# A change to a kernel

A Trainium2 kernel in raw Bass. Each change is traced through the code before it is run; then its result is given, and at the end why.

## The inputs

From the reference program:

~~~python
D_MODEL = 1024
BATCH = 1
SEQ = 256
DEPTH = 2
GRID_W = 64
CTX_LEN = 256
CHUNK = 64
CONV_W = 5
EPS = 1e-6
MIN_LOWER = 1e-30
SSD_HEADS = 8
SSD_HEAD_DIM = 64
SSD_WIDTH = SSD_HEADS * SSD_HEAD_DIM
SSD_GROUPS = 2
SSD_STATE = 128
SSD_CONV_DIM = SSD_WIDTH + 2 * SSD_GROUPS * SSD_STATE
HGRN_HEADS = 4
HGRN_KEY_DIM = 64
HGRN_HEAD_DIM = 64
HGRN_KEY_WIDTH = HGRN_HEADS * HGRN_KEY_DIM
HGRN_WIDTH = HGRN_HEADS * HGRN_HEAD_DIM
GDN_HEADS = 4
GDN_KEY_DIM = 64
GDN_HEAD_DIM = 64
GDN_KEY_WIDTH = GDN_HEADS * GDN_KEY_DIM
GDN_WIDTH = GDN_HEADS * GDN_HEAD_DIM
GDN_CONV_DIM = 2 * GDN_KEY_WIDTH + GDN_WIDTH
MIX_WIDTH = SSD_WIDTH + HGRN_WIDTH + GDN_WIDTH
SSD_IN = SSD_WIDTH + SSD_CONV_DIM + 2 * SSD_HEADS
HGRN_IN = 3 * HGRN_KEY_WIDTH + 2 * HGRN_WIDTH
GDN_IN = GDN_CONV_DIM + 4 * GDN_HEADS + GDN_WIDTH
IN_COLS = SSD_IN + HGRN_IN + GDN_IN
N_EXPERTS = 64
TOP_K = 8
EXPERT_DIM = 256
SHARED_DIM = 256
ROUTED_SCALE = 2.5
EXPERT_BLOCK = 128
~~~

The reference program's inputs, by name, type and shape:

~~~text
x: float32 [1, 256, 1024]
c: float32 [1, 1024]
ctx: float32 [1, 256, 1024]
c_ctx: float32 [1024]
w_mod: float32 [2, 1024, 6144]
b_mod: float32 [2, 6144]
norm_mix: float32 [2, 1024]
w_in: float32 [2, 1024, 3872]
ssd_conv_w: float32 [2, 5, 1024]
ssd_conv_b: float32 [2, 1024]
ssd_dt_bias: float32 [2, 2, 8]
ssd_a_log: float32 [2, 2, 8]
ssd_d: float32 [2, 8]
ssd_norm: float32 [2, 512]
hgrn_lb: float32 [2, 256]
hgrn_norm: float32 [2, 64]
gdn_conv_w: float32 [2, 5, 768]
gdn_dt_bias: float32 [2, 2, 4]
gdn_a_log: float32 [2, 2, 4]
gdn_norm: float32 [2, 64]
w_out: float32 [2, 1024, 1024]
norm_ffn: float32 [2, 1024]
router_w: float32 [2, 1024, 64]
router_bias: float32 [2, 64]
exp_gate: float32 [2, 64, 1024, 256]
exp_up: float32 [2, 64, 1024, 256]
exp_down: float32 [2, 64, 256, 1024]
sh_gate: float32 [2, 1024, 256]
sh_up: float32 [2, 1024, 256]
sh_down: float32 [2, 256, 1024]
norm_final: float32 [1024]
~~~

## The kernel

This version passes the check below. Parts that the changes do not touch are left out, as marked.

~~~python
import math
from contextlib import ExitStack
import numpy as np
import concourse.bass as bass
from concourse import mybir
F32 = mybir.dt.float32
I32 = mybir.dt.int32
U32 = mybir.dt.uint32
ALU = mybir.AluOpType
ACT = mybir.ActivationFunctionType
AX = mybir.AxisListType
P = 128
DEPTH = 2
DM = 1024
KT = DM // P
CTX = 256
SEQ = 256
TOK = CTX + SEQ
NT = TOK // P
GRID_W = 64
ROWS = SEQ // GRID_W
TAPS = 5
HALF = TAPS // 2
EPS = 1e-6
HS, NG, NSTATE = 8, 2, 128
HH = 4
HD = 64
SW = HS * HD
HW = HH * HD
NDEC = HS + HH
SSD_IN = SW + SW + 2 * NG * NSTATE + 2 * HS
HGRN_IN = 5 * HW
GDN_IN = 3 * HW + 4 * HH + HW
COL_HGRN = SSD_IN
COL_GDN = SSD_IN + HGRN_IN
CT = 14
LEVELS = 7
NE, TOPK, ED = 64, 8, 256
ROUTED_SCALE = 2.5
CAP = TOK
NBLK = CAP // P
NSLOT = 4
BW = 256
RSIZE = 33700
NEG = -1e30
SKIP = 1 << 20
CPAD = CTX + 2 * HALF
RPAD = GRID_W + 2 * HALF
LINE = CPAD + ROWS * RPAD
CONV = LINE - 2 * HALF
IN_BLOCKS = (
    [("conv", SW + BW * i, i) for i in range(4)]
    + [("conv", COL_GDN + BW * i, 4 + i) for i in range(3)]
    + [("hq", COL_HGRN, 0), ("gate", 0, 0), ("gate", BW, 1),
       ("gate", COL_HGRN + 4 * HW, 2), ("gate", COL_GDN + 3 * HW + 4 * HH, 3)]
    + [("val", COL_HGRN + 3 * HW, 0), ("hf", COL_HGRN + HW, 0), ("hf", COL_HGRN + 2 * HW, 1)]
)
N_CONV = 7
N_IN = len(IN_BLOCKS)
MW = 512
N_MOD = 6 * DM // MW
N_OUT = DM // BW
RING = N_IN + N_OUT + 3
R_BMOD, R_NMIX, R_NFFN = 0, 48, 56
R_CWS, R_CBS, R_CWG = 64, 104, 112
N_PRM = 142
UB = (0, 4, 6)
PRM_DMAS = 12
NROW_DMAS = 3
OVER = (NBLK - 1) * NE
ORDER = ((0, 1, 2, 3), (1, 0, 3, 2))
UNITS = [(i, d, ORDER[d][i]) for i in range(NT) for d in range(2)]
SEEN = {}
for _n, (_i, _d, _c) in enumerate(UNITS):
    SEEN.setdefault(_c, _n)
def late(ap, w, d):
    half = slice(w // 2, w) if d == 0 else slice(0, w // 2)
    return ap.rearrange("p t (n w) -> p t n w", w=w)[:, :, :, half]
def early(ap, w, d):
    return late(ap, w, 1 - d)
def line_rows(ap):
    return ap[:, CPAD:CPAD + (ROWS - 1) * RPAD + RPAD].rearrange("p (r x) -> p r x", r=ROWS)[:, :, 0:GRID_W]
def build(nc, A, out, scratch):
    f_dram, acc_dram, acc_odd, tab_dram = scratch
    with ExitStack() as ctx:
        def sb(name, shape, dt=F32):
            return ctx.enter_context(nc.sbuf_tensor(name, shape, dt))
        def sem(name):
            return ctx.enter_context(nc.semaphore(name))
# ... lines 90 to 92 left out
        X = sb("X", [P, 2, DM])
        ring = sb("ring", [P, 2, KT, BW])
        ident = sb("ident", [P, P])
        tri = sb("tri", [P, 2, P])
        negm = sb("negm", [P, 2, P])
        triS = sb("triS", [P, P])
        ones = sb("ones", [P, P])
        bd = sb("bd", [P, P])
# ... lines 101 to 103 left out
        cst = sb("cst", [P, 4])
        condT = sb("condT", [P, 2, KT])
        stage = sb("stage", [P, 2, P])
        prm = sb("prm", [P, N_PRM])
        low = sb("low", [P, DEPTH, 2])
        lowv = sb("lowv", [P, 3, 2])
        mod = sb("mod", [P, 48, 2])
# ... lines 111 to 124 left out
        R = sb("R", [P, RSIZE])
        at = [0]
        def cut(*shape):
            n = math.prod(shape)
            v = R[:, at[0]:at[0] + n]
            at[0] += n
            if len(shape) == 2:
                v = v.rearrange("p (a b) -> p a b", a=shape[0])
            if len(shape) == 3:
                v = v.rearrange("p (a b c) -> p a b c", a=shape[0], b=shape[1])
            return v
        cv = cut(CT, TOK)
        hq = cut(2, TOK)
# ... lines 138 to 140 left out
        val = cut(NT, HW)
# ... lines 142 to 148 left out
        lnw = cut(TOK)
        lnx = cut(TOK)
        sqw = cut(2, TOK)
# ... lines 152 to 154 left out
        E = cut(NDEC, P)
        AT = cut(HH, P)
        NTm = cut(2, HH, P)
        W = cut(2, 4, P)
# ... lines 159 to 176 left out
        da = cut(NT, 2, NDEC)
# ... lines 178 to 190 left out
        wgu, wdn = [], []
# ... lines 192 to 229 left out
        ps = ctx.enter_context(nc.psum_tensor("ps", [P, 8, 512], F32))
        PER = {}
        def signal(name, per_layer=0):
            PER[name] = per_layer
            S[name] = sem(name)
        S = {}
# ... lines 236 to 238 left out
        U = len(UNITS)
# ... lines 240 to 274 left out
        def tk(c):
            return slice(c * P, (c + 1) * P)
        def bank(b, n=1):
            return ps[:, b:b + n, :].rearrange("p b f -> p (b f)")
        def bc(ap, *shape):
            return ap.to_broadcast([P, *shape])
        @block.sync
        def _(sp):
            def past():
                sp.sem_inc(S["past"], 1)
            def wait(name, n, l):
                sp.wait_ge(S[name], l * PER[name] + n)
                past()
            sp.dma_start(h[:, 0:2, :], A["ctx"][0].rearrange("(c p) f -> p c f", p=P)).then_inc(S["head_loaded"], 16)
            sp.dma_start(h[:, 2:4, :], A["x"][0].rearrange("(c p) f -> p c f", p=P)).then_inc(S["head_loaded"], 16)
            sp.dma_start(stage[0:KT, 0, :], A["c_ctx"].rearrange("(k p) -> k p", p=P)).then_inc(S["head_loaded"], 16)
            sp.dma_start(stage[KT:2 * KT, 0, :], A["c"].rearrange("o (k p) -> (o k) p", p=P)).then_inc(S["head_loaded"], 16)
            sp.dma_start(stage[0:4, 1, :], A["hgrn_lb"].rearrange("l (t p) -> (l t) p", p=P)).then_inc(S["head_loaded"], 16)
            with sp.Fori(0, DEPTH) as l:
                L1 = bass.ds(l, 1)
                wmod = A["w_mod"][L1].rearrange("o (k p) n -> p (o k) n", p=P)
                for s in range(NSLOT):
                    sp.dma_start(wgu[s][:, :, :], wmod[:, :, s * MW:(s + 1) * MW]).then_inc(S[f"w{s}"], 16)
                wait("h_ready", 1, l)
                def param(dst, src):
                    sp.dma_start(dst, src).then_inc(S["prm_loaded"], 16)
                param(stage[R_BMOD:R_BMOD + 48, 0, :], A["b_mod"][L1].rearrange("o (r p) -> (o r) p", p=P))
                param(stage[R_NMIX:R_NMIX + 8, 0, :], A["norm_mix"][L1].rearrange("o (r p) -> (o r) p", p=P))
                param(stage[R_NFFN:R_NFFN + 8, 0, :], A["norm_ffn"][L1].rearrange("o (r p) -> (o r) p", p=P))
                param(stage[0:40, 1, :], A["ssd_conv_w"][L1].rearrange("o j (t p) -> (o j t) p", p=P))
                param(stage[40:48, 1, :], A["ssd_conv_b"][L1].rearrange("o (t p) -> (o t) p", p=P))
                param(stage[48:78, 1, :], A["gdn_conv_w"][L1].rearrange("o j (t p) -> (o j t) p", p=P))
                param(dtb[:, :, 0:HS], A["ssd_dt_bias"][L1].to_broadcast([P, 2, HS]))
                param(dtb[:, :, HS:NDEC], A["gdn_dt_bias"][L1].to_broadcast([P, 2, HH]))
                param(alog[:, :, 0:HS], A["ssd_a_log"][L1].to_broadcast([P, 2, HS]))
                param(alog[:, :, HS:NDEC], A["gdn_a_log"][L1].to_broadcast([P, 2, HH]))
                param(dsk[:, :], A["ssd_d"][L1].to_broadcast([P, HS]))
                param(rbias[:, :], A["router_bias"][L1].to_broadcast([P, NE]))
                def ring_block(n, dst, src):
                    wait("ring_used", n + 1, l)
                    sp.dma_start(dst, src).then_inc(S[f"ring_full{n % 2}"], 16)
                with sp.Fori(1, N_MOD // NSLOT) as i:
                    for s in range(NSLOT):
                        sp.wait_ge(S["mod_used"], l * N_MOD + i * NSLOT + (s + 1 - NSLOT))
                        past()
                        sp.dma_start(wgu[s][:, :, :], wmod[:, :, bass.ds(i * (NSLOT * MW) + s * MW, MW)]).then_inc(S[f"w{s}"], 16)
                win = A["w_in"][L1].rearrange("o (k p) n -> p (o k) n", p=P)
                sp.dma_start(wsm[:, :, 0:16], win[:, :, 3 * SW:3 * SW + 16]).then_inc(S["small_loaded"], 16)
                sp.dma_start(wsm[:, :, 16:32], win[:, :, COL_GDN + 3 * HW:COL_GDN + 3 * HW + 16]).then_inc(S["small_loaded"], 16)
                for n, (_, col, _) in enumerate(IN_BLOCKS):
                    m = n
                    ring_block(m, ring[:, m % 2, :, :], win[:, :, col:col + BW])
                for c in range(NT):
                    sp.dma_start(acc_odd[tk(c), :].rearrange("p (a b) -> p a b", b=P),
                                 zero[:, :].unsqueeze(1).to_broadcast([P, KT, P])).then_inc(S["acc_zeroed"], 16)
                sp.dma_start(rw[:, :, :], A["router_w"][L1].rearrange("o (k p) n -> p (o k) n", p=P)).then_inc(S["rw_loaded"], 16)
                wout = A["w_out"][L1].rearrange("o (k p) n -> p (o k) n", p=P)
                for n in range(N_OUT):
                    m = N_IN + n
                    ring_block(m, ring[:, m % 2, :, :], wout[:, :, n * BW:(n + 1) * BW])
                    if n == 0:
                        wait("hgrn_done", U, l)
                        for q in range(1):
                            sp.dma_start(nrow[:, 0:SW], A["ssd_norm"][L1].to_broadcast([P, SW])).then_inc(S["nrow_loaded"], 16)
                            sp.dma_start(nrow[:, SW:SW + HD], A["hgrn_norm"][L1].to_broadcast([P, HD])).then_inc(S["nrow_loaded"], 16)
                            sp.dma_start(nrow[:, SW + HW:SW + HW + HD], A["gdn_norm"][L1].to_broadcast([P, HD])).then_inc(S["nrow_loaded"], 16)
                for n, name in enumerate(("sh_gate", "sh_up")):
                    m = N_IN + N_OUT + n
# ... lines 343 to 347 left out
                def expert(s, e):
                    one = bass.ds(e, 1)
                    sp.dma_start(wgu[s][:, :, 0:ED], gate_w[:, one].rearrange("p e k n -> p (e k) n")).then_inc(S[f"w{s}"], 16)
                    sp.dma_start(wgu[s][:, :, ED:2 * ED], up_w[:, one].rearrange("p e k n -> p (e k) n")).then_inc(S[f"w{s}"], 16)
                    sp.dma_start(wdn[s][:, :, :], down_w[:, one].rearrange("p e k n -> p (e k) n")).then_inc(S[f"w{s}"], 16)
                for s in range(NSLOT):
# ... lines 354 to 371 left out
                sp.sem_inc(S["past"], 1)
                over = sp.value_load(flagi[0:1, 0:1], min_val=0, max_val=1)
                with sp.If(over > 0):
                    with sp.Fori(1, NBLK) as b:
                        with sp.Fori(0, NE) as e:
# ... lines 377 to 380 left out
                            with sp.If(need > 0):
                                sp.dma_start(wgu[0][:, :, 0:ED], gate_w[:, one].rearrange("p e k n -> p (e k) n")).then_inc(S["ov_w"], 16)
                                sp.dma_start(wgu[0][:, :, ED:2 * ED], up_w[:, one].rearrange("p e k n -> p (e k) n")).then_inc(S["ov_w"], 16)
                                sp.dma_start(wdn[0][:, :, :], down_w[:, one].rearrange("p e k n -> p (e k) n")).then_inc(S["ov_w"], 16)
                                sp.dma_start(idxS[0][:, :], tab_dram[bass.ds(b * P, P), one, :].rearrange("p o t -> p (o t)")).then_inc(S["ov_tab"], 16)
                            with sp.Else():
                                sp.sem_inc(S["ov_w"], 48)
# ... lines 388 to 395 left out
                sp.dma_start(sums, acc_dram.rearrange("(c p) f -> p c f", p=P)).then_inc(S["even_loaded"], 16)
            sp.wait_ge(S["h_ready"], DEPTH + 1)
            sp.dma_start(grow[:, 0, :], A["norm_final"].rearrange("(o f) -> o f", o=1).to_broadcast([P, DM])).then_inc(S["head_loaded"], 16)
            for c in range(2):
# ... lines 400 to 403 left out
        def _(pool):
            G = nc.gpsimd
            def wait(name, n, l):
                pool.wait_ge(S[name], l * PER[name] + n)
                pool.sem_inc(S["past"], 1)
            def do(ins, name=None, n=1):
                if name:
                    ins.then_inc(S[name], n)
                pool.drain()
# ... lines 413 to 480 left out
                def gather(s, e):
                    pool.wait_ge(S["idx_in"], l * NE + e + 1)
                    pool.sem_inc(S["past"], 1)
                    def rows(n):
                        pool.indirect_dma_start(xg[s][0:n, :], None, f_dram, bass.IndirectOffsetOnAxis(idxG[s][0:n, 0:1].bitcast(U32), 0),
                                                bounds_check=TOK - 1, oob_is_err=False).then_inc(S[f"gathered{s}"], 16)
                    by_count(e, rows)
                def by_count(e, rows):
                    at_ = slice(e, e + 1) if isinstance(e, int) else bass.ds(e, 1)
                    wide = pool.value_load(more[0:1, at_], min_val=0, max_val=1)
                    with pool.If(wide > 0):
                        rows(P)
                    with pool.Else():
                        rows(HD)
# ... lines 495 to 500 left out
                            pool.sem_inc(S["past"], 1)
# ... lines 502 to 504 left out
                    pool.sem_inc(S["past"], 1)
                    if not (first and s < 2):
                        pool.wait_ge(S[f"scattered{s % 2}"], l * (8 * NE) + i * 32 + (s // 2) * 16)
                        pool.sem_inc(S["past"], 1)
                    def rows(n):
                        pool.indirect_dma_start((acc_dram, acc_odd)[s % 2], bass.IndirectOffsetOnAxis(idxS[s][0:n, 0:1].bitcast(U32), 0),
                                                oe[s % 2][0:n, :], None, bounds_check=TOK - 1, oob_is_err=False,
                                                compute_op=ALU.add).then_inc(S[f"scattered{s % 2}"], 16)
# ... lines 513 to 529 left out
                        pool.sem_inc(S["past"], 1)
# ... lines 531 to 539 left out
                            pool.sem_inc(S["past"], 1)
# ... lines 541 to 553 left out
        def _(act):
            C = nc.scalar
            def wait(name, n, l):
                act.wait_ge(S[name], l * PER[name] + n)
            def do(ins, name=None):
                if name:
                    ins.then_inc(S[name], 1)
                act.drain()
            def f(out_, in_, func, name=None, **kw):
                do(C.activation(out_, in_, func, **kw), name)
            act.wait_ge(S["const_pool"], 1)
            act.wait_ge(S["cond_ps"], 1)
            f(condT[:, :, :].rearrange("p a k -> p (a k)"), ps[:, 0, 0:2 * KT], ACT.Silu, "cond_sb")
            act.wait_ge(S["const_ready"], 2)
            f(low[:, :, :], low[:, :, :], ACT.Exp, "cond_sb")
            def norm_turn(q, l):
                wait("sumsq", q + 1, l)
                f(st[:, 4:8], st[:, 0:4], ACT.Ln, scale=1.0 / DM, bias=cst[:, 0:1])
                f(st[:, 8:12], st[:, 4:8], ACT.Exp, "rstd", scale=-0.5)
                for c in range(NT):
                    wait("xT_ps", q * NT + c + 1, l)
                    for k in range(KT // 2, KT):
                        ins = C.activation(featT[:, k, tk(c)], bank(4 + 2 * (c % 2), 2)[:, tk(k)], ACT.Identity,
                                           scale=amul[:, q, k, c // 2:c // 2 + 1], bias=mod[:, 24 * q + k, c // 2:c // 2 + 1])
                    do(ins, "feat_a")
            with act.Fori(0, DEPTH) as l:
                wait("h_ready", 1, l)
                with act.Fori(0, N_MOD // NSLOT) as i:
                    for s in range(NSLOT):
                        act.wait_ge(S["mod_used"], l * N_MOD + i * NSLOT + (s + 1))
                        f(X[0:2, s % 2, 0:MW], ps[0:2, 4 + s % 2, :], ACT.Identity, "mod_row")
                wait("mod_sb", 1, l)
                norm_turn(0, l)
                for n in range(N_CONV):
                    for half in range(2):
                        t = 2 * n + half
                        wait("conv_out", t + 1, l)
                        b = prm[:, R_CBS + t:R_CBS + t + 1] if t < 8 else cst[:, 3:4]
                        C.activation(cv[:, t, 0:CTX], cvo[:, half, 0:CTX], ACT.Silu, bias=b)
                        do(C.activation(cv[:, t, CTX:TOK].rearrange("p (r x) -> p r x", r=ROWS),
                                        line_rows(cvo[:, half, :]), ACT.Silu, bias=b), "silu_out")
                for n in range(N_CONV, N_IN):
                    kind, _, i = IN_BLOCKS[n]
                    b0 = UB[n % 3]
                    wait("u_ps", n + 1, l)
                    if kind == "hq":
                        f(hq[:, :, :], ps[:, b0:b0 + 2, :], ACT.Silu, "u_act")
                    elif kind == "gate":
                        f(gates[:, :, i * BW:(i + 1) * BW], bank(b0, 2).rearrange("p (c f) -> p c f", c=NT), ACT.Silu, "u_act")
                    elif kind == "val":
                        f(val[:, :, :], bank(b0, 2).rearrange("p (c f) -> p c f", c=NT), ACT.Identity, "u_act")
                    else:
                        f(logf[:, i, :, :], ps[:, b0:b0 + 2, :], ACT.Identity, "u_act")
                wait("sp_x", 1, l)
                f(nega[:, :, :], alog[:, :, :], ACT.Exp)
                f(beta[:, :, :, :], beta[:, :, :, :], ACT.Exp, scale=-1.0)
                f(spw[:, 1, :], spw[:, 0, :], ACT.Abs)
                f(spw[:, 1, :], spw[:, 1, :], ACT.Exp, scale=-1.0)
                f(spw[:, 2, :], spw[:, 1, :], ACT.Ln, "sp_exp", bias=ones[:, 0:1])
                wait("low_c", 1, l)
                f(lowv[:, 1, :], lowv[:, 1, :], ACT.Ln)
                f(lowv[:, 1, :], lowv[:, 1, :], ACT.Identity, "lowl", bias=cst[:, 2:3])
                f(hwt[:, :, :], logf[:, :, :, :].rearrange("p a b t -> p (a b) t"), ACT.Abs)
                f(hwt[:, :, :], hwt[:, :, :], ACT.Exp, scale=-1.0)
                f(hwt[:, :, :], hwt[:, :, :], ACT.Ln, "hg_b", bias=ones[:, 0:1])
                wait("hg_c", 1, l)
                f(hwt[:, :, :], hwx[:, :, :], ACT.Abs)
                f(hwt[:, :, :], hwt[:, :, :], ACT.Exp, scale=-1.0)
                f(hwt[:, :, :], hwt[:, :, :], ACT.Ln, "hg_d", bias=ones[:, 0:1])
                wait("hg_e", 1, l)
                f(hk[:, :, :, :].rearrange("p a b t -> p (a b) t"), hwt[:, :, :], ACT.Exp, "hg_f")
                wait("cum_dve", 1, l)
                f(eacs[:, :, :, :], acs[:, :, :, :], ACT.Exp)
                f(wend[:, :, :, :], wend[:, :, :, :], ACT.Exp)
                f(etot[:, :, :, :], etot[:, :, :, :], ACT.Exp, "cum_act")
                for t in range(4):
                    wait("l2_ps", t + 1, l)
                    f(lnw[:, :], ps[:, t % 2, :], ACT.Ln, bias=cst[:, 0:1])
                    if t:
                        wait("l2_done", t, l)
                    f(lnx[:, :], lnw[:, :], ACT.Exp, "l2_act", scale=-0.5, bias=cst[:, 1:2] if t < 2 else cst[:, 3:4])
                for c in range(NT):
                    wait("tok_ps", c + 1, l)
                    b0 = 4 * (c % 2)
                    C.activation(Btok[:, c, :], ps[:, b0 + 1, 0:HW], ACT.Identity)
                    do(C.activation(Ktok[:, c, :], ps[:, b0 + 1, HW:2 * HW], ACT.Identity), "tok_a")
                def levels_exp(u):
                    wait("b_ready", u + 1, l)
                    f(e7[:, :, :], e7[:, :, :], ACT.Abs)
                    f(e7[:, :, :], e7[:, :, :], ACT.Exp, scale=-1.0)
                    f(e1[:, :], e1[:, :], ACT.Exp, "hexp", scale=-1.0)
                levels_exp(0)
                for u in range(U):
# ... lines 647 to 653 left out
                    for j in range(1, LEVELS):
                        for hf in range(2):
                            wait("p_ps", 2 * (u * LEVELS + j) + hf + 1, l)
                            f(Pm[:, 2 * hf:2 * hf + 2, :].rearrange("p h t -> p (h t)"), ps[:, 1 + hf, 0:2 * P], ACT.Identity, "p_sb")
                        if j == 5:
# ... lines 659 to 679 left out
                def turned(e, b):
                    act.wait_ge(S["xt_ps"], e + 1)
                    do(C.activation(xgT[b][:, 0:4, :].rearrange("p k t -> p (k t)"), ps[:, 0, :], ACT.Identity), "xt_sb")
                def silu(e, b):
                    act.wait_ge(S["gu_ps"], e + 1)
                    f(sg[b].rearrange("p k t -> p (k t)"), ps[:, 2 + b, 0:ED], ACT.Silu, "gu_silu")
                def act_step(i, s, ahead):
                    e = l * NE + i * NSLOT + s
                    if ahead > 1:
                        silu(e + 1, (s + 1) % 2)
                    if ahead > 2:
                        turned(e + 2, s % 2)
                    act.wait_ge(S["idx_out"], e + 1)
                    if not (isinstance(i, int) and i == 0 and s < 2):
                        act.wait_ge(S[f"scattered{s % 2}"], l * (8 * NE) + i * 32 + (s // 2) * 16)
                    act.wait_ge(S["dn_ps"], e + 1)
                    f(oe[s % 2][:, 0:512], ps[:, 4 + 2 * (s % 2), :], ACT.Identity, "oe_act", scale=idxS[s][:, 1:2])
# ... lines 697 to 707 left out
                act.sem_inc(S["past"], 1)
# ... lines 709 to 723 left out
        def _(dve):
            V = nc.vector
            def wait(name, n, l):
                dve.wait_ge(S[name], l * PER[name] + n)
            def do(ins, name=None):
                if name:
                    ins.then_inc(S[name], 1)
                dve.drain()
            def tt(out_, a, b, op, name=None):
                do(V.tensor_tensor(out_, a, b, op), name)
            def ts(out_, a, s1, s2, op0, op1=None, name=None):
                do(V.tensor_scalar(out_, a, s1, s2, op0, *(() if op1 is None else (op1,))), name)
            def stt(out_, a, s_, b, op0, op1, name=None):
                do(V.scalar_tensor_tensor(out_, a, s_, b, op0, op1), name)
            def cp(out_, in_, name=None):
                do(V.tensor_copy(out_, in_), name)
            dve.wait_ge(S["const_pool"], 1)
# ... lines 741 to 749 left out
            dve.drain().then_inc(S["const_ready"], 1)
            dve.wait_ge(S["cond_ps"], 1)
            cp(low[:, :, :].rearrange("p l t -> p (l t)"), ps[:, 3, 0:4])
            tt(lowv[:, 0, :], low[:, 0, :], low[:, 1, :], ALU.max)
            tt(low[:, :, :], low[:, :, :], lowv[:, 0:1, :].to_broadcast([P, DEPTH, 2]), ALU.subtract, "const_ready")
            dve.wait_ge(S["cond_sb"], 2)
            tt(lowv[:, 0, :], low[:, 0, :], low[:, 1, :], ALU.add)
            do(V.reciprocal(lowv[:, 1, :], lowv[:, 0, :]))
# ... lines 758 to 761 left out
            dve.wait_ge(S["head_loaded"], 16 * 5)
            dve.drain().then_inc(S["h_ready"], 1)
            def norm_turn(q, l):
                for c in range(NT):
                    V.tensor_tensor_reduce(out=X[:, c % 2, :], in0=h[:, c, :], in1=h[:, c, :], scale=1.0, scalar=0.0,
                                           op0=ALU.mult, op1=ALU.add, accum_out=st[:, c:c + 1])
                    dve.drain()
                dve.drain().then_inc(S["sumsq"], 1)
                wait("rstd", q + 1, l)
                for c in range(NT):
                    if c >= 2:
                        wait("xT_ps", q * NT + c - 1, l)
                    ts(X[:, c % 2, :], h[:, c, :], st[:, 8 + c:9 + c], None, ALU.mult, name="xn")
                    if c >= 1:
                        turned(q, c - 1, l)
                turned(q, NT - 1, l)
            def turned(q, c, l):
                wait("xT_ps", q * NT + c + 1, l)
                for k in range(KT // 2):
                    ins = V.tensor_scalar(featT[:, k, tk(c)], bank(4 + 2 * (c % 2), 2)[:, tk(k)],
                                          amul[:, q, k, c // 2:c // 2 + 1], mod[:, 24 * q + k, c // 2:c // 2 + 1],
                                          ALU.mult, ALU.add)
                do(ins, "feat_d")
            with dve.Fori(0, DEPTH) as l:
                L1 = bass.ds(l, 1)
                wait("prm_ps", 1, l)
                cp(prm[:, :], ps[:, 1, 0:N_PRM])
                cp(lowv[:, 0, :], low[:, L1, :].rearrange("p o t -> p (o t)"))
                ts(lowv[:, 2, :], lowv[:, 0, :], -1.0, 1.0, ALU.mult, ALU.add)
                ts(lowv[:, 1, :], lowv[:, 0, :], 1e-30, float(2.0 ** 40), ALU.max, ALU.mult, "low_c")
                wait("mod_ps", 1, l)
                tt(mod[:, :, :], ps[:, 2, 0:96].rearrange("p (r j) -> p r j", j=2),
                   prm[:, R_BMOD:R_BMOD + 48].unsqueeze(2).to_broadcast([P, 48, 2]), ALU.add)
                for q in range(2):
                    ts(amul[:, q, :, :], mod[:, 24 * q + 8:24 * q + 16, :], 1.0, None, ALU.add)
                    tt(amul[:, q, :, :], amul[:, q, :, :],
                       prm[:, R_NMIX + 8 * q:R_NMIX + 8 * q + 8].unsqueeze(2).to_broadcast([P, KT, 2]), ALU.mult)
                dve.drain().then_inc(S["mod_sb"], 1)
# ... lines 800 to 840 left out
                tt(spw[:, 1, :], spw[:, 1, :], spw[:, 3, :], ALU.mult)
                tt(spw[:, 1, :], spw[:, 1, :], spw[:, 2, :], ALU.mult)
                stt(dtf, spw[:, 0, :], 0.0, spw[:, 1, :], ALU.max, ALU.add)
                stt(da[:, :, :, :].rearrange("p c d h -> p c (d h)"), dt_[:, :, :, :].rearrange("p c d h -> p c (d h)"), -1.0,
                    nega[:, :, :].rearrange("p d h -> p (d h)").unsqueeze(1).to_broadcast([P, NT, 2 * NDEC]),
                    ALU.mult, ALU.mult, "sp_done")
                wait("u_act", N_IN - N_CONV, l)
                wait("lowl", 1, l)
                raw = logf[:, :, :, :].rearrange("p a b t -> p (a b) t")
                ls = hk[:, :, :, :].rearrange("p a b t -> p (a b) t")
                for q in range(4):
                    V.tensor_scalar(hwx[:, q, :], raw[:, q, :], -1.0, lowv[:, 1, q % 2:q % 2 + 1], ALU.mult, ALU.add)
                dve.drain()
                wait("hg_b", 1, l)
                stt(ls, raw, 0.0, hwt[:, :, :], ALU.min, ALU.subtract)
                dve.drain().then_inc(S["hg_c"], 1)
                wait("cum_ps", 1, l)
                for d in range(2):
                    cp(acs[:, :, d, :], ps[:, 2, 48 * d:48 * d + 48].rearrange("p (c h) -> p c h", c=NT))
# ... lines 860 to 865 left out
                for t in range(4):
                    if t >= 2:
                        wait("l2_ps", t - 1, l)
                    tt(sqw[:, t % 2, :], cv[:, 8 + t, :], cv[:, 8 + t, :], ALU.mult, "l2_sq")
                    if t >= 1:
                        wait("l2_act", t, l)
                        tt(cv[:, 7 + t, :], cv[:, 7 + t, :], lnx[:, :], ALU.mult, "l2_done")
                wait("l2_act", 4, l)
                tt(cv[:, 11, :], cv[:, 11, :], lnx[:, :], ALU.mult, "l2_done")
                wait("hg_f", 1, l)
# ... lines 876 to 907 left out
                def decays(u, heads_, b, name):
                    _, d, c = UNITS[u]
                    for j in heads_:
                        V.scalar_tensor_tensor(E[:, j, :], ps[:, b + (j % HS) // 4, tk(j % 4)], acs[:, c, d, j:j + 1], negm[:, d, :],
                                               ALU.subtract, ALU.add)
                    dve.drain().then_inc(S[name], 1)
# ... lines 914 to 980 left out
                            dve.sem_inc(S["past"], 1)
# ... lines 982 to 1124 left out
                def x_half(e, b):
                    dve.wait_ge(S["xt_ps"], e + 1)
                    cp(xgT[b][:, 4:8, :].rearrange("p k t -> p (k t)"), ps[:, 1, :], "xt_sb")
                def gate_up(e, b):
                    dve.wait_ge(S["gu_silu"], e + 1)
                    tt(hTe[b].rearrange("p k t -> p (k t)"), sg[b].rearrange("p k t -> p (k t)"), ps[:, 2 + b, ED:2 * ED], ALU.mult, "gu_mul")
                def slots_of(idx, e, name):
                    at_ = slice(e, e + 1) if isinstance(e, int) else bass.ds(e, 1)
                    cp(idx[:, :].bitcast(I32), tabA[:, at_, :].rearrange("p a t -> p (a t)").bitcast(I32), name)
# ... lines 1134 to 1144 left out
                        dve.sem_inc(S["past"], 1)
# ... lines 1146 to 1184 left out
                for c in range(NT):
                    tt(sums[:, c, :], sums[:, c, :], yraw[:, c, :], ALU.add)
                    tt(sums[:, c, :], sums[:, c, :], bank(2 * (c // 2), 2), ALU.mult)
                    tt(h[:, c, :], h[:, c, :], sums[:, c, :], ALU.add)
                dve.drain().then_inc(S["h_ready"], 1)
            for c in range(2):
                V.tensor_tensor_reduce(out=X[:, c, :], in0=h[:, 2 + c, :], in1=h[:, 2 + c, :], scale=1.0, scalar=0.0,
# ... lines 1192 to 1200 left out
        def _(pe):
            MM = nc.tensor.matmul
            def wait(name, n, l):
                pe.wait_ge(S[name], l * PER[name] + n)
            def mm(out_, lhsT, rhs, start=True, stop=True):
                return MM(out_, lhsT, rhs, start=start, stop=stop)
            def turn(out_, in_):
                k = in_.shape[0]
                return nc.tensor.transpose(out_, in_, ident[0:k, 0:k])
            def column(ap):
                return ap.to_broadcast([P, P])
            def ring_wait(m, l):
                pe.wait_ge(S[f"ring_full{m % 2}"], l * (16 * RING // 2) + 16 * (m // 2 + 1))
            W_MOD = 16 * N_MOD // NSLOT
            pe.wait_ge(S["const_ready"], 1)
            pe.wait_ge(S["head_loaded"], 16 * 5)
            turn(ps[:, 0, 0:2 * KT], stage[0:2 * KT, 0, :])
            turn(ps[:, 3, 0:4], stage[0:4, 1, :]).then_inc(S["cond_ps"], 1)
            def norm_turn(q, l):
                for c in range(NT):
                    wait("xn", q * NT + c + 1, l)
                    if c >= 2:
                        wait("feat_d", q * NT + c - 1, l)
                        wait("feat_a", q * NT + c - 1, l)
                    for k in range(KT):
                        ins = turn(bank(4 + 2 * (c % 2), 2)[:, tk(k)], X[:, c % 2, tk(k)])
                    ins.then_inc(S["xT_ps"], 1)
            with pe.Fori(0, DEPTH) as l:
                wait("h_ready", 1, l)
                wait("prm_loaded", 16 * PRM_DMAS, l)
                pe.sem_inc(S["past"], 1)
                turn(ps[:, 1, 0:64], stage[0:64, 0, :])
                turn(ps[:, 1, 64:N_PRM], stage[0:N_PRM - 64, 1, :]).then_inc(S["prm_ps"], 1)
                with pe.Fori(0, N_MOD // NSLOT) as i:
                    def mod_turn(s):
                        pe.wait_ge(S["mod_row"], l * N_MOD + i * NSLOT + (s + 1))
                        pe.sem_inc(S["past"], 1)
                        for q in range(MW // P):
                            mm(ps[:, 2, bass.ds(i * (NSLOT * 8) + (s * 8 + q * 2), 2)], X[0:2, s % 2, tk(q)], ident[0:2, 0:2])
                    for s in range(NSLOT):
                        pe.wait_ge(S[f"w{s}"], l * PER["w0"] + i * 16 + 16)
                        for k in range(KT):
                            ins = mm(ps[0:2, 4 + s % 2, :], condT[:, :, k], wgu[s][:, k, :], k == 0, k == KT - 1)
                        ins.then_inc(S["mod_used"], 1)
                        if s:
                            mod_turn(s - 1)
                    mod_turn(NSLOT - 1)
                pe.drain().then_inc(S["mod_ps"], 1)
                wait("mod_sb", 1, l)
                norm_turn(0, l)
                wait("feat_d", NT, l)
                wait("feat_a", NT, l)
                wait("small_loaded", 32, l)
                for c in range(NT):
                    for k in range(KT):
                        ins = mm(ps[:, 3, 32 * c:32 * c + 32], featT[:, k, tk(c)], wsm[:, k, :], k == 0, k == KT - 1)
                ins.then_inc(S["sm_ps"], 1)
                for n, (kind, _, _) in enumerate(IN_BLOCKS):
# ... lines 1259 to 1261 left out
                    if n >= 3:
                        wait("u_dve", n - 2, l) if n - 3 < N_CONV else wait("u_act", n - 2 - N_CONV, l)
                    if kind in ("conv", "hq", "hf"):
                        for half in range(2):
                            for k in range(KT):
                                ins = mm(ps[:, b0 + half, :], ring[:, m % 2, k, tk(half)], featT[:, k, :], k == 0, k == KT - 1)
                    else:
                        for c in range(NT):
                            for k in range(KT):
                                ins = mm(bank(b0, 2)[:, c * BW:(c + 1) * BW], featT[:, k, tk(c)], ring[:, m % 2, k, :], k == 0, k == KT - 1)
                    ins.then_inc(S["u_ps"], 1)
                    pe.drain().then_inc(S["ring_used"], 1)
                wait("sp_done", 1, l)
                for d in range(2):
                    mm(ps[:, 2, 48 * d:48 * d + 48], tri[:, d, :], da[:, :, d, :])
                mm(ps[:, 2, 96:192], ones[:, :], da[:, :, :, :].rearrange("p c d h -> p (c d h)")).then_inc(S["cum_ps"], 1)
                wait("u_act", N_IN - N_CONV, l)
                for t in range(4):
                    wait("l2_sq", t + 1, l)
                    if t >= 2:
                        wait("l2_act", t - 1, l)
                    mm(ps[:, t % 2, :], bd[:, :], sqw[:, t % 2, :]).then_inc(S["l2_ps"], 1)
                wait("l2_done", 4, l)
                wait("cum_dve", 1, l)
                wait("silu_out", CT, l)
                for c in range(NT):
                    b0 = 4 * (c % 2)
                    if c >= 2:
                        wait("tok_d", c - 1, l)
                        wait("tok_a", c - 1, l)
# ... lines 1292 to 1302 left out
                def key_products(u, par):
                    _, _, c = UNITS[u]
                    rows = slice(par * HD, (par + 1) * HD)
                    for a in range(2):
                        mm(ps[:, 5 * par, tk(a)], cv[rows, 10 + a, tk(c)], cv[rows, 10 + a, tk(c)])
                        mm(ps[:, 5 * par, tk(2 + a)], cv[rows, 10 + a, tk(c)], cv[rows, 8 + a, tk(c)])
                def decay_rows(u, heads_, b):
                    _, d, c = UNITS[u]
                    for j in heads_:
                        mm(ps[:, b + (j % HS) // 4, tk(j % 4)], column(da[:, c, d, j:j + 1]), tri[:, d, :])
                def pre_a(u):
                    key_products(u, 0)
                    decay_rows(u, range(HS), 6)
                def pre_b(u):
                    _, d, c = UNITS[u]
                    key_products(u, 1)
                    decay_rows(u, range(HS, NDEC), 4)
                    for j in range(HH):
                        ins = mm(ps[:, 1, tk(j)], column(beta[:, c, d, j:j + 1]), ident[:, :])
                    ins.then_inc(S["pre_ps"], 1)
                pre_a(0)
                pre_b(0)
                for u, (i, d, c) in enumerate(UNITS):
# ... lines 1326 to 1328 left out
                    for j in range(LEVELS):
                        wait("nt_ready", u * LEVELS + j + 1, l)
                        for hf in range(2):
                            if j:
                                wait("t_ready", 2 * (u * LEVELS + j - 1) + hf + 1, l)
                            for q in range(2):
                                ins = mm(ps[:, 1 + hf, tk(q)], NTm[:, j % 2, 2 * hf + q, :], W[:, hf, q, :] if j else ident[:, :])
# ... lines 1336 to 1364 left out
                        for hf in range(2):
                            if j:
                                wait("p_sb", 2 * (u * (LEVELS - 1) + j - 1) + hf + 1, l)
                                for q in range(2):
                                    got, b = Pm[:, 2 * hf + q, :], (3, 0)[hf]
# ... lines 1370 to 1419 left out
                def gate_rows(first, name, b0):
                    for j in range(2):
                        for k in range(KT):
                            ins = mm(bank(b0 + 2 * j, 2)[:, tk(k)], column(mod[:, first + k, j:j + 1]), ident[:, :])
                        if name:
                            ins.then_inc(S[name], 1)
                    return ins
# ... lines 1427 to 1491 left out
                def rows_T(s, n):
                    pe.wait_ge(S[f"gathered{s}"], n)
                    for k in range(KT):
                        ins = turn(bank(0, 2)[:, tk(k)], xg[s][:, tk(k)])
                    ins.then_inc(S["xt_ps"], 1)
                def gate_up_T(b, s, n):
                    for q in range(4):
                        for k in range(KT):
                            ins = mm(ps[:, 2 + b, q * P:q * P + n], wgu[s][:, k, tk(q)], xgT[b][:, k, 0:n], k == 0, k == KT - 1)
                    return ins
                def gate_up(e, at_, s, ws):
                    b = s % 2
                    pe.wait_ge(S["xt_sb"], e * 2 + 2)
                    pe.wait_ge(S[f"w{s}"], ws)
                    pe.sem_inc(S["past"], 1)
                    wide = pe.value_load(more[0:1, at_], min_val=0, max_val=1)
                    with pe.If(wide > 0):
                        gate_up_T(b, s, P).then_inc(S["gu_ps"], 1)
                    with pe.Else():
                        gate_up_T(b, s, HD).then_inc(S["gu_ps"], 1)
# ... lines 1512 to 1540 left out
                pe.sem_inc(S["past"], 1)
# ... lines 1542 to 1567 left out
_INS = ["x", "c", "ctx", "c_ctx", "w_mod", "b_mod", "norm_mix", "w_in", "ssd_conv_w", "ssd_conv_b", "ssd_dt_bias",
# ... lines 1569 to 1571 left out
def kernel(**inputs):
# ... lines 1573 to 1575 left out
    arrays, A = {}, {}
    for name in _INS:
        a = np.ascontiguousarray(inputs[name])
        arrays[f"in_{name}"] = a
        A[name] = nc.dram_tensor(f"in_{name}", a.shape, mybir.dt.from_np(a.dtype), kind="ExternalInput").ap()
    out = nc.dram_tensor("out", (1, SEQ, DM), F32, kind="ExternalOutput").ap()
    scratch = (nc.dram_tensor("ffn_rows", (TOK, DM), F32, kind="Internal").ap(),
               nc.dram_tensor("ffn_sum_even", (TOK, DM), F32, kind="Internal").ap(),
               nc.dram_tensor("ffn_sum_odd", (TOK, DM), F32, kind="Internal").ap(),
               nc.dram_tensor("slots", (CAP, NE, 2), F32, kind="Internal").ap())
# ... lines 1586 to 1589 left out
~~~

## The check

Each version is built for the chip and then run in the instruction-level simulator with its race detector on. The run must end, and the outputs must be finite and agree with the reference within bounds. A version can fail by a data race, a semaphore race, a deadlock, NaN or inf, wrong values, a read of memory that it has not written, or a refusal by the build. The simulator fills memory that was never written with NaN and refuses most reads of bytes that still belong to an earlier tile.

## Change 1, to the kernel above

~~~diff
--- before.py
+++ after.py
@@ -51,9 +51,8 @@
 IN_BLOCKS = (
     [("conv", SW + BW * i, i) for i in range(4)]
     + [("conv", COL_GDN + BW * i, 4 + i) for i in range(3)]
-    + [("hq", COL_HGRN, 0), ("gate", 0, 0), ("gate", BW, 1),
-       ("gate", COL_HGRN + 4 * HW, 2), ("gate", COL_GDN + 3 * HW + 4 * HH, 3)]
-    + [("val", COL_HGRN + 3 * HW, 0), ("hf", COL_HGRN + HW, 0), ("hf", COL_HGRN + 2 * HW, 1)]
+    + [("hf", COL_HGRN + HW, 0), ("hf", COL_HGRN + 2 * HW, 1), ("hq", COL_HGRN, 0), ("val", COL_HGRN + 3 * HW, 0)]
+    + [("gate", 0, 0), ("gate", BW, 1), ("gate", COL_HGRN + 4 * HW, 2), ("gate", COL_GDN + 3 * HW + 4 * HH, 3)]
 )
 N_CONV = 7
 N_IN = len(IN_BLOCKS)
@@ -292,10 +291,6 @@
             sp.dma_start(stage[0:4, 1, :], A["hgrn_lb"].rearrange("l (t p) -> (l t) p", p=P)).then_inc(S["head_loaded"], 16)
             with sp.Fori(0, DEPTH) as l:
                 L1 = bass.ds(l, 1)
-                wmod = A["w_mod"][L1].rearrange("o (k p) n -> p (o k) n", p=P)
-                for s in range(NSLOT):
-                    sp.dma_start(wgu[s][:, :, :], wmod[:, :, s * MW:(s + 1) * MW]).then_inc(S[f"w{s}"], 16)
-                wait("h_ready", 1, l)
                 def param(dst, src):
                     sp.dma_start(dst, src).then_inc(S["prm_loaded"], 16)
                 param(stage[R_BMOD:R_BMOD + 48, 0, :], A["b_mod"][L1].rearrange("o (r p) -> (o r) p", p=P))
@@ -310,6 +305,9 @@
                 param(alog[:, :, HS:NDEC], A["gdn_a_log"][L1].to_broadcast([P, 2, HH]))
                 param(dsk[:, :], A["ssd_d"][L1].to_broadcast([P, HS]))
                 param(rbias[:, :], A["router_bias"][L1].to_broadcast([P, NE]))
+                wmod = A["w_mod"][L1].rearrange("o (k p) n -> p (o k) n", p=P)
+                for s in range(NSLOT):
+                    sp.dma_start(wgu[s][:, :, :], wmod[:, :, s * MW:(s + 1) * MW]).then_inc(S[f"w{s}"], 16)
                 def ring_block(n, dst, src):
                     wait("ring_used", n + 1, l)
                     sp.dma_start(dst, src).then_inc(S[f"ring_full{n % 2}"], 16)
@@ -577,7 +575,6 @@
                                            scale=amul[:, q, k, c // 2:c // 2 + 1], bias=mod[:, 24 * q + k, c // 2:c // 2 + 1])
                     do(ins, "feat_a")
             with act.Fori(0, DEPTH) as l:
-                wait("h_ready", 1, l)
                 with act.Fori(0, N_MOD // NSLOT) as i:
                     for s in range(NSLOT):
                         act.wait_ge(S["mod_used"], l * N_MOD + i * NSLOT + (s + 1))
@@ -592,7 +589,7 @@
                         C.activation(cv[:, t, 0:CTX], cvo[:, half, 0:CTX], ACT.Silu, bias=b)
                         do(C.activation(cv[:, t, CTX:TOK].rearrange("p (r x) -> p r x", r=ROWS),
                                         line_rows(cvo[:, half, :]), ACT.Silu, bias=b), "silu_out")
-                for n in range(N_CONV, N_IN):
+                def u_copy(n):
                     kind, _, i = IN_BLOCKS[n]
                     b0 = UB[n % 3]
                     wait("u_ps", n + 1, l)
@@ -604,6 +601,14 @@
                         f(val[:, :, :], bank(b0, 2).rearrange("p (c f) -> p c f", c=NT), ACT.Identity, "u_act")
                     else:
                         f(logf[:, i, :, :], ps[:, b0:b0 + 2, :], ACT.Identity, "u_act")
+                def l2_norms(t):
+                    wait("l2_ps", t + 1, l)
+                    f(lnw[:, :], ps[:, 2 + t % 2, :], ACT.Ln, bias=cst[:, 0:1])
+                    if t:
+                        wait("l2_done", t, l)
+                    f(lnx[:, :], lnw[:, :], ACT.Exp, "l2_act", scale=-0.5, bias=cst[:, 1:2] if t < 2 else cst[:, 3:4])
+                u_copy(N_CONV)
+                u_copy(N_CONV + 1)
                 wait("sp_x", 1, l)
                 f(nega[:, :, :], alog[:, :, :], ACT.Exp)
                 f(beta[:, :, :, :], beta[:, :, :, :], ACT.Exp, scale=-1.0)
@@ -616,22 +621,26 @@
                 f(hwt[:, :, :], logf[:, :, :, :].rearrange("p a b t -> p (a b) t"), ACT.Abs)
                 f(hwt[:, :, :], hwt[:, :, :], ACT.Exp, scale=-1.0)
                 f(hwt[:, :, :], hwt[:, :, :], ACT.Ln, "hg_b", bias=ones[:, 0:1])
+                u_copy(N_CONV + 2)
                 wait("hg_c", 1, l)
                 f(hwt[:, :, :], hwx[:, :, :], ACT.Abs)
                 f(hwt[:, :, :], hwt[:, :, :], ACT.Exp, scale=-1.0)
                 f(hwt[:, :, :], hwt[:, :, :], ACT.Ln, "hg_d", bias=ones[:, 0:1])
+                u_copy(N_CONV + 3)
                 wait("hg_e", 1, l)
                 f(hk[:, :, :, :].rearrange("p a b t -> p (a b) t"), hwt[:, :, :], ACT.Exp, "hg_f")
                 wait("cum_dve", 1, l)
                 f(eacs[:, :, :, :], acs[:, :, :, :], ACT.Exp)
                 f(wend[:, :, :, :], wend[:, :, :, :], ACT.Exp)
                 f(etot[:, :, :, :], etot[:, :, :, :], ACT.Exp, "cum_act")
-                for t in range(4):
-                    wait("l2_ps", t + 1, l)
-                    f(lnw[:, :], ps[:, t % 2, :], ACT.Ln, bias=cst[:, 0:1])
-                    if t:
-                        wait("l2_done", t, l)
-                    f(lnx[:, :], lnw[:, :], ACT.Exp, "l2_act", scale=-0.5, bias=cst[:, 1:2] if t < 2 else cst[:, 3:4])
+                u_copy(N_CONV + 4)
+                l2_norms(0)
+                l2_norms(1)
+                u_copy(N_CONV + 5)
+                l2_norms(2)
+                l2_norms(3)
+                u_copy(N_CONV + 6)
+                u_copy(N_CONV + 7)
                 for c in range(NT):
                     wait("tok_ps", c + 1, l)
                     b0 = 4 * (c % 2)
@@ -785,12 +794,12 @@
             with dve.Fori(0, DEPTH) as l:
                 L1 = bass.ds(l, 1)
                 wait("prm_ps", 1, l)
-                cp(prm[:, :], ps[:, 1, 0:N_PRM])
+                cp(prm[:, :], ps[:, 7, 0:N_PRM])
                 cp(lowv[:, 0, :], low[:, L1, :].rearrange("p o t -> p (o t)"))
                 ts(lowv[:, 2, :], lowv[:, 0, :], -1.0, 1.0, ALU.mult, ALU.add)
                 ts(lowv[:, 1, :], lowv[:, 0, :], 1e-30, float(2.0 ** 40), ALU.max, ALU.mult, "low_c")
                 wait("mod_ps", 1, l)
-                tt(mod[:, :, :], ps[:, 2, 0:96].rearrange("p (r j) -> p r j", j=2),
+                tt(mod[:, :, :], ps[:, 6, 0:96].rearrange("p (r j) -> p r j", j=2),
                    prm[:, R_BMOD:R_BMOD + 48].unsqueeze(2).to_broadcast([P, 48, 2]), ALU.add)
                 for q in range(2):
                     ts(amul[:, q, :, :], mod[:, 24 * q + 8:24 * q + 16, :], 1.0, None, ALU.add)
@@ -844,7 +853,7 @@
                 stt(da[:, :, :, :].rearrange("p c d h -> p c (d h)"), dt_[:, :, :, :].rearrange("p c d h -> p c (d h)"), -1.0,
                     nega[:, :, :].rearrange("p d h -> p (d h)").unsqueeze(1).to_broadcast([P, NT, 2 * NDEC]),
                     ALU.mult, ALU.mult, "sp_done")
-                wait("u_act", N_IN - N_CONV, l)
+                wait("u_act", 2, l)
                 wait("lowl", 1, l)
                 raw = logf[:, :, :, :].rearrange("p a b t -> p (a b) t")
                 ls = hk[:, :, :, :].rearrange("p a b t -> p (a b) t")
@@ -1225,18 +1234,14 @@
                     for k in range(KT):
                         ins = turn(bank(4 + 2 * (c % 2), 2)[:, tk(k)], X[:, c % 2, tk(k)])
                     ins.then_inc(S["xT_ps"], 1)
+            pe.wait_ge(S["cond_sb"], 1)
             with pe.Fori(0, DEPTH) as l:
-                wait("h_ready", 1, l)
-                wait("prm_loaded", 16 * PRM_DMAS, l)
-                pe.sem_inc(S["past"], 1)
-                turn(ps[:, 1, 0:64], stage[0:64, 0, :])
-                turn(ps[:, 1, 64:N_PRM], stage[0:N_PRM - 64, 1, :]).then_inc(S["prm_ps"], 1)
                 with pe.Fori(0, N_MOD // NSLOT) as i:
                     def mod_turn(s):
                         pe.wait_ge(S["mod_row"], l * N_MOD + i * NSLOT + (s + 1))
                         pe.sem_inc(S["past"], 1)
                         for q in range(MW // P):
-                            mm(ps[:, 2, bass.ds(i * (NSLOT * 8) + (s * 8 + q * 2), 2)], X[0:2, s % 2, tk(q)], ident[0:2, 0:2])
+                            mm(ps[:, 6, bass.ds(i * (NSLOT * 8) + (s * 8 + q * 2), 2)], X[0:2, s % 2, tk(q)], ident[0:2, 0:2])
                     for s in range(NSLOT):
                         pe.wait_ge(S[f"w{s}"], l * PER["w0"] + i * 16 + 16)
                         for k in range(KT):
@@ -1245,7 +1250,12 @@
                         if s:
                             mod_turn(s - 1)
                     mod_turn(NSLOT - 1)
+                wait("prm_loaded", 16 * PRM_DMAS, l)
+                pe.sem_inc(S["past"], 1)
+                turn(ps[:, 7, 0:64], stage[0:64, 0, :])
+                turn(ps[:, 7, 64:N_PRM], stage[0:N_PRM - 64, 1, :]).then_inc(S["prm_ps"], 1)
                 pe.drain().then_inc(S["mod_ps"], 1)
+                wait("h_ready", 1, l)
                 wait("mod_sb", 1, l)
                 norm_turn(0, l)
                 wait("feat_d", NT, l)
@@ -1271,18 +1281,21 @@
                                 ins = mm(bank(b0, 2)[:, c * BW:(c + 1) * BW], featT[:, k, tk(c)], ring[:, m % 2, k, :], k == 0, k == KT - 1)
                     ins.then_inc(S["u_ps"], 1)
                     pe.drain().then_inc(S["ring_used"], 1)
-                wait("sp_done", 1, l)
-                for d in range(2):
-                    mm(ps[:, 2, 48 * d:48 * d + 48], tri[:, d, :], da[:, :, d, :])
-                mm(ps[:, 2, 96:192], ones[:, :], da[:, :, :, :].rearrange("p c d h -> p (c d h)")).then_inc(S["cum_ps"], 1)
+                    if n == N_CONV + 2:
+                        wait("sp_done", 1, l)
+                        for d in range(2):
+                            mm(ps[:, 2, 48 * d:48 * d + 48], tri[:, d, :], da[:, :, d, :])
+                        mm(ps[:, 2, 96:192], ones[:, :], da[:, :, :, :].rearrange("p c d h -> p (c d h)")).then_inc(S["cum_ps"], 1)
+                    if n in (N_CONV + 4, N_CONV + 5):
+                        wait("cum_dve", 1, l)
+                        for t in range(2):
+                            t += 2 * (n - N_CONV - 4)
+                            wait("l2_sq", t + 1, l)
+                            if t >= 2:
+                                wait("l2_act", t - 1, l)
+                            mm(ps[:, 2 + t % 2, :], bd[:, :], sqw[:, t % 2, :]).then_inc(S["l2_ps"], 1)
                 wait("u_act", N_IN - N_CONV, l)
-                for t in range(4):
-                    wait("l2_sq", t + 1, l)
-                    if t >= 2:
-                        wait("l2_act", t - 1, l)
-                    mm(ps[:, t % 2, :], bd[:, :], sqw[:, t % 2, :]).then_inc(S["l2_ps"], 1)
                 wait("l2_done", 4, l)
-                wait("cum_dve", 1, l)
                 wait("silu_out", CT, l)
                 for c in range(NT):
                     b0 = 4 * (c % 2)
~~~

### Trace

1. The diff, in order.
- `IN_BLOCKS`: same eight non-conv blocks, reordered to hf, hf, hq, val, gate x4.
- SP: the first four `wmod` loads (`wgu[0..3]`, `w0..w3`) move after the 12 `param` loads. `wait("h_ready", 1, l)` goes. The params write `stage`, `dtb`, `alog`, `dsk`, `rbias`.
- ACT: its `h_ready` wait at the layer's top goes. Block copies become `u_copy(n)`, spread among the decay work. `l2_norms` reads banks 2 and 3 instead of 0 and 1.
- DVE: `prm` from bank 7 (was 1), `mod` from bank 6 (was 2), `u_act` wait down to 2.
- PE: new wait `cond_sb` >= 1 before the loop. The `h_ready` wait and the prm turns move after the mod loop. Mod columns go to bank 6, prm to bank 7. Cum and l2 matmuls move inside the block loop, with l2 into banks 2 and 3.

2. Block order and banks. Indices 7..14 are hf0, hf1, hq, val, gate0..3. `UB[n % 3]` gives first banks 4, 6, 0, 4, 6, 0, 4, 6, so blocks use 0-1, 4-5 and 6-7. Banks 2 and 3 stay out of the rotation. Each `u_copy` takes kind and index from the table, so hq, logf, val and gates get the same columns as before. The length is still 15, so `N_IN` and `RING` are unchanged.

3. Can the PE and ACT block each other in the new block loop? PE block 9 needs `u_act` only if n-3 >= 7, so it waits on `u_dve` 7.
After block 9 it waits for `sp_done`, which depends on ACT's `sp_exp`. ACT reaches that after `u_copy(7)` and `u_copy(8)`, both already produced.
Block 10 needs `u_act` 1, block 11 needs 2, block 12 needs 3 (`u_copy(9)`, after `hg_b`), block 13 needs 4 (`u_copy(10)`, after `hg_d`), block 14 needs 5 (`u_copy(11)`, after `cum_act`).
DVE needs `u_act` 2 and `hg_b` before `hg_c`, then `cum_ps`, which the PE issues after block 9. No cycle appears in the printed lines. The lines around `hg_e` and `cum_dve` are left out.

4. The l2 chain. After block 11 the PE waits `cum_dve`, then t=0 and t=1: `l2_sq` 1 and 2. After block 12: t=2 waits `l2_sq` 3 and `l2_act` 1, t=3 waits 4 and 2.
ACT does `u_copy(11)`, norms 0 and 1, `u_copy(12)`, norms 2 and 3. Norm 1's Exp waits `l2_done` 1. DVE posts that after `l2_act` 1 inside its t=1 trip, and its `sqw` for t=2 waits `l2_ps` 1. Block 12's matmuls precede t=2, and need only `u_act` 3, so ACT's `u_copy(12)` is met. Closed: no cycle.
Bank 2 held the cum sums; `cum_dve` is waited before t=0 overwrites it. Bank 3 held the small products of `sm_ps`; DVE reads these before `sp_done`, as the `dt`/`beta` inputs, though that copy is in left-out lines.

5. Does ACT's dependence on logf hold early? `hwt` reads logf after `u_copy(7)` and `u_copy(8)` on ACT itself, with a drain after each `f`. DVE's `raw` reads logf after `u_act` 2, exactly the two hf blocks. That reduced count matches the new order.

6. Mod phase banks. The row products use 4 and 5, columns use bank 6, prm uses 7. In layer 1 the PE now starts these before DVE's final `h_ready`. DVE's tail reads `bank(2 * (c // 2), 2)`, that is banks 0..3, disjoint from 4..7. `mod_ps` follows the turns through `pe.drain()`, and `prm_ps` sits on the last turn; DVE waits for each before reading. Then `norm_turn(0)` reuses banks 4..7 only after `mod_sb`, which DVE posts after reading both. ACT's `low_c` wait comes after the mod rows, so the later prm turns block nothing.

7. PE start in layer 0. `condT` is written by ACT with `cond_sb`. The old order came through `h_ready`, since DVE waits `cond_sb` 2. The new wait is `cond_sb` >= 1. ACT posts Silu first and Exp second, in one FIFO queue with drains, so value 1 means `condT` is written. `condT` is covered.

8. SP start in layer 0, the removed wait. SP issues:
`sp.dma_start(stage[0:KT, 0, :], A["c_ctx"]...)` on partitions 0..7, half 0;
`sp.dma_start(stage[KT:2 * KT, 0, :], A["c"]...)` on 8..15, half 0;
`sp.dma_start(stage[0:4, 1, :], A["hgrn_lb"]...)` on 0..3, half 1.
Then, with l = 0, the first statements in the body are the params:
`param(stage[R_BMOD:R_BMOD + 48, 0, :], ...)` with R_BMOD = 0, so partitions 0..47 of half 0;
`param(stage[0:40, 1, :], ...)` on partitions 0..39 of half 1.
These overlap all three head loads. Is anything between them? Formerly `wait("h_ready", 1, l)` stood there. DVE increments `h_ready` after `cond_sb` 2 and `head_loaded` 80, hence after the PE's turns had read `stage`. Now the diff's context runs straight from the `hgrn_lb` load through `with sp.Fori(0, DEPTH)`, `L1 = ...`, `def param` and the first `param`. No wait is printed or left out in that stretch.

9. Does queue order stand in for that wait? The Trainium skill's DMA page says that two DMAs through the same engine or queue are not ordered in their writes, and that only the completion semaphore orders them. So the write of `c_ctx` to partitions 0..7 and the write of `b_mod` to 0..47 are unordered.

10. The reader too. The PE waits `const_ready` 1 and `head_loaded` 80, then does `turn(ps[:, 0, 0:2 * KT], stage[0:2 * KT, 0, :])` and `turn(ps[:, 3, 0:4], stage[0:4, 1, :])`. SP never waits for `cond_ps` or anything after it before issuing the params. The read of stage partitions 0..15 therefore has no ordering against the `b_mod` write. By timing the param DMAs follow the head loads closely, so the turn may well read `b_mod` rows in place of the conditioning. That would also give wrong values, but the unordered pair exists on every schedule.

11. Layer 1. SP reaches the params after its last waits of layer 0. `stage` was last read by the PE in layer 0's prm turns, long since acknowledged through the ring and mod waits. Readers of `rbias`, `dsk` and `alog` are earlier phases. No further fault is visible here.

12. Weighing. The rotation, banks 2/3 and 6/7, and the `u_act` count hold in the printed lines. The removed SP wait leaves the first-layer param DMAs unordered with both the head loads and the PE's reads of `stage`. This comes at the very start, and a detector should report it before any output is compared; wrong values rank behind. The forecast is a data race.

Verdict before the run: it fails with a data race (chance of passing: 4 in 100).

### Result

The version failed with a data race.

~~~text
RaceCondition: Single-core race (core 0)
WRITE(stage) without proper synchronization with prior op WRITE(stage) that updates head_loaded to 48, but this WRITE only waited on head_loaded >= 0. Both are SDMA packets (numbered per (queue, engine) ring, over the whole run, in the order their producers registered them): prior is packets on HWDGE queue of SP (qSPDynamicHW) engines 0,1,2,3,4,5,6,7 (#2 on engine 0); current is packets on HWDGE queue of SP (qSPDynamicHW) engines 0,1,2,3,4,5,6,7,8,9,10,11,12,13,14,15 (#5 on engine 0): the two DMAs spray these bytes over their engines differently (or the simulator does not know which engine mov [cut]
Prior Instruction I-54 :  SP DMACopy out=[dt.float32@stage_set:[[256, 8], [1, 128]]] in=[dt.float32@in_c_ctx_set:[[128, 8], [1, 128]]] queue=qSPDynamicHW mode=Copy oob_is_err=True cce_op=AluOpType.bypass single_packet=False ant_dge_precooked=True  update:S[head_loaded]+=16
Current Instruction I-66 :  SP DMACopy out=[dt.float32@stage_set:[[256, 48], [1, 128]], R64[SP_bcreg0_lo:SP_bcreg0_hi]] in=[dt.float32@in_b_mod_set:R[SP_tmp_64][[128, 48], [1, 128]], R64[SP_bcreg0_lo:SP_bcreg0_hi]] queue=qSPDynamicHW mode=Copy oob_is_err=True cce_op=AluOpType.bypass single_packet=False ant_dge_precooked=True  update:S[prm_loaded]+=16
~~~

## Trying a fix

Steps 8 to 10 found this fault. Prior I-54 is the `c_ctx` load into 8 rows of `stage`, taking `head_loaded` to 48; current I-66 is the 48-row `b_mod` param, which waited only for `head_loaded` >= 0. `cond_ps` before SP's loop orders both writes and PE's reads.

~~~diff
--- before.py
+++ after.py
@@ -290,4 +290,6 @@
             sp.dma_start(stage[KT:2 * KT, 0, :], A["c"].rearrange("o (k p) -> (o k) p", p=P)).then_inc(S["head_loaded"], 16)
             sp.dma_start(stage[0:4, 1, :], A["hgrn_lb"].rearrange("l (t p) -> (l t) p", p=P)).then_inc(S["head_loaded"], 16)
+            sp.wait_ge(S["cond_ps"], 1)
+            past()
             with sp.Fori(0, DEPTH) as l:
                 L1 = bass.ds(l, 1)
~~~

The PE posts `cond_ps` on its second turn of `stage`, after `head_loaded` 80, so the first params follow all head loads and both reads. The PE reaches it without needing anything from SP's loop, so no deadlock arises. Later layers keep the moved waits. The remaining risk is a second race hidden by this early stop, likely in the block loop, in the bank moves or in unprinted lines; the printed chains look closed. Chance of passing: 80 in 100.

The patched version passed the check.

The pass confirms that the `cond_ps` wait closes the reported pair and that no other fault stops this check; the patched version was not run on a chip. The wait holds more than `stage` needs: in layer 0 the four `wmod` loads and the six parameter loads into `dtb`, `alog`, `dsk` and `rbias`, which touch no `stage`, are also held until `cond_ps`. "Later layers keep the moved waits" is wrong for SP and ACT: their `h_ready` waits at the layer's top are removed; PE's moved.

## Why change 1 failed

The rule that decides the case is on the Trainium skill's DMA page: sharing a queue does not order the writes of two DMAs; a wait that follows the earlier one's full completion count, directly or through another engine, does.

Before the change SP's `wait("h_ready", 1, l)` supplied that order, since DVE posts `h_ready` after `head_loaded` 80 and `cond_sb` 2.

A chip would be exposed too: a `c_ctx` write that lands last leaves wrong `b_mod` rows, and a `b_mod` write that lands before PE's turn reads `stage` gives wrong conditioning. Change 1 was not run on a chip.

The trace in hindsight. The forecast was right. Steps 8 and 9 decided it: they name the two writes, their overlap and the missing wait. Step 4's claim about bank 3 and step 11's about the readers of `rbias` and `dsk` rested on left-out lines, and step 3 left the lines around `hg_e` and `cum_dve` open. Step 11 is wrong that the mod waits acknowledge layer 0's prm turns: after the change PE posts its last `mod_used` of the layer before those turns, so of the two only the ring waits cover them. The patched version leaves the new block order, banks and `u_act` counts alone, so its pass settles those doubts for this check. Step 10's second hazard, PE's turns reading `stage` while the parameters land, is not in the message; the patched version closes it by the same `cond_ps` wait.

To carry over. When a wait ahead of a DMA is removed, list the earlier DMAs into the buffer it fills and that buffer's readers, and find for each a wait, direct or through another engine, that covers its completion. Order on the queue does not cover an earlier write; within one ring it covers only an earlier DMA's read.
